# A change to a kernel

A Trainium2 kernel in Tile. Each change is traced through the code before it is run; then its result is given, and at the end why.

## The inputs

From the reference program:

~~~python
D_MODEL = 2048
BATCH = 1
SEQ = 256
DEPTH = 1
HEAD_DIM = 128
MIXER_HEADS = D_MODEL // 256
BRANCH_WIDTH = MIXER_HEADS * HEAD_DIM
N_BRANCHES = 3
FOX_HEADS = MIXER_HEADS
FOX_HEAD_DIM = HEAD_DIM
FOX_W = FOX_HEADS * FOX_HEAD_DIM
Q_BLOCK = 128
MLA_HEADS = MIXER_HEADS
MLA_Q_RANK = D_MODEL // 4
MLA_KV_RANK = D_MODEL // 4
MLA_NOPE_DIM = 128
MLA_ROPE_DIM = 64
MLA_V_DIM = 128
ROPE_THETA = 10000.0
GDN_HEADS = MIXER_HEADS
GDN_HEAD_DIM = HEAD_DIM
GDN_W = GDN_HEADS * GDN_HEAD_DIM
GDN_CONV = 4
GDN_CHUNK = 64
D_FF = 4 * D_MODEL
EPS = 1e-6
IN_SPLIT_SIZES = (FOX_W, FOX_W, FOX_W, FOX_HEADS,
                  MLA_Q_RANK, MLA_KV_RANK, MLA_ROPE_DIM,
                  3 * GDN_W, GDN_W, GDN_HEADS, GDN_HEADS,
                  N_BRANCHES * D_MODEL)
D_IN = sum(IN_SPLIT_SIZES)
kernel_name = 'hybrid_fox_mla_gdn_gated_parallel_block'
_drawn_inputs = setup_inputs
def setup_inputs(seed: int = 0) -> dict:
    key = jax.random.key(seed)
    ks = jax.random.split(key, 20)
    nrm = lambda k, shape, fan_in: jax.random.normal(k, shape, jnp.float32) * (fan_in ** -0.5)
    gain = lambda k, shape: 1.0 + 0.02 * jax.random.normal(k, shape, jnp.float32)
    dt = jnp.exp(jax.random.uniform(ks[10], (DEPTH, GDN_HEADS), jnp.float32,
                                    minval=math.log(1e-3), maxval=math.log(1e-1)))
    return {
        'x': jax.random.normal(ks[0], (BATCH, SEQ, D_MODEL), jnp.float32),
        'attn_norm': gain(ks[1], (DEPTH, D_MODEL)),
        'w_in': nrm(ks[2], (DEPTH, D_MODEL, D_IN), D_MODEL),
        'fox_fgate_bias': 2.0 + 0.5 * jax.random.normal(ks[3], (DEPTH, FOX_HEADS), jnp.float32),
        'mla_q_norm': gain(ks[4], (DEPTH, MLA_Q_RANK)),
        'mla_kv_norm': gain(ks[5], (DEPTH, MLA_KV_RANK)),
        'w_mla_uq': nrm(ks[6], (DEPTH, MLA_Q_RANK, MLA_HEADS, MLA_NOPE_DIM + MLA_ROPE_DIM), MLA_Q_RANK),
        'w_mla_ukv': nrm(ks[7], (DEPTH, MLA_KV_RANK, MLA_HEADS, MLA_NOPE_DIM + MLA_V_DIM), MLA_KV_RANK),
        'gdn_conv': nrm(ks[8], (DEPTH, GDN_CONV, 3 * GDN_W), GDN_CONV),
        'gdn_a_log': jnp.log(jax.random.uniform(ks[9], (DEPTH, GDN_HEADS), jnp.float32, minval=1.0, maxval=16.0)),
        'gdn_dt_bias': dt + jnp.log(-jnp.expm1(-dt)),
        'gdn_out_norm': gain(ks[11], (DEPTH, GDN_HEAD_DIM)),
        'w_branch': nrm(ks[12], (DEPTH, N_BRANCHES, BRANCH_WIDTH, D_MODEL), BRANCH_WIDTH),
        'w_out': nrm(ks[13], (DEPTH, D_MODEL, D_MODEL), D_MODEL),
        'mlp_norm': gain(ks[14], (DEPTH, D_MODEL)),
        'w_up': nrm(ks[15], (DEPTH, D_MODEL, D_FF), D_MODEL),
        'w_down': nrm(ks[16], (DEPTH, D_FF, D_MODEL), D_FF),
        'final_norm': gain(ks[17], (D_MODEL,)),
    }
def setup_inputs(seed=0):
    import zlib
    import numpy as np
    out = dict(_drawn_inputs(seed))
    spreads = {}
    factors = {'attn_norm': 4.028,
     'mla_q_norm': 24.116,
     'mla_kv_norm': 25.509,
     'gdn_out_norm': 21.669,
     'mlp_norm': 12.03,
     'final_norm': 22.374,
     'fox_fgate_bias': 2.991}
    for name, (base, spread) in spreads.items():
        noise = np.random.default_rng([zlib.crc32(name.encode()), seed]).standard_normal(out[name].shape)
        drawn = base * np.exp(spread * noise) if base else spread * noise
        out[name] = __import__('jax').numpy.asarray(drawn.astype(out[name].dtype))
    for name, factor in factors.items():
        out[name] = (out[name] * factor).astype(out[name].dtype)
    return out
~~~

## The kernel

This version passes the check below. Parts that the changes do not touch are left out, as marked.

~~~python
import math
from contextlib import ExitStack
import numpy as np
import concourse.bass as bass
import concourse.tile as tile
from concourse import mybir
from concourse._compat import with_exitstack
F32 = mybir.dt.float32
F32R = mybir.dt.float32r
I32 = mybir.dt.int32
AF = mybir.ActivationFunctionType
ALU = mybir.AluOpType
AX = mybir.AxisListType
P = 128
DM = 2048
S = 256
NH = 8
HD = 128
DFF = 8192
EPS = 1e-6
NEG = -1.0e30
C_FQ, C_FK, C_FV, C_FF = 0, 1024, 2048, 3072
C_CQ, C_CKV, C_KPE = 3080, 3592, 4104
C_GQKV, C_GZ, C_GB, C_GA, C_GATE = 4168, 7240, 8264, 8272, 8280
K_ID, K_U, K_MASK, K_M1, K_M2, K_COS, K_SIN, K_TI = 0, 128, 256, 512, 640, 768, 832, 896
K_W = K_TI + 512
def shape_constants():
# ... lines 28 to 32 left out
    b = j // 32
    c[:, K_M1:K_M1 + P] = (b[None, :] == b[:, None] + 1) & (b[:, None] % 2 == 0)
    c[:, K_M2:K_M2 + P] = (j[:, None] < 64) & (j[None, :] >= 64)
    inv = np.float32(10000.0) ** (-np.arange(0, 64, 2, dtype=np.float32) / np.float32(64))
    ang = np.arange(S, dtype=np.float32)[:, None] * inv[None, :].astype(np.float32)
# ... lines 38 to 46 left out
def decoder_kernel(ctx: ExitStack, tc: tile.TileContext, x, attn_norm, w_in, fox_fgate_bias, mla_q_norm,
# ... lines 48 to 50 left out
    V, A, PE, G = nc.vector, nc.scalar, nc.tensor, nc.gpsimd
    x, out = x[0], out[0]
    w_in, w_uq, w_ukv = w_in[0], w_mla_uq[0], w_mla_ukv[0]
    def pool(name, bufs, space=None):
        if space is None:
            return ctx.enter_context(tc.tile_pool(name=name, bufs=bufs))
        return ctx.enter_context(tc.tile_pool(name=name, bufs=bufs, space=space))
    cp = pool("cp", 1)
    wp = pool("wp", 4)
    mp = pool("mp", 14)
    tp = pool("tp", 3)
    sp = pool("sp", 1)
    pm = pool("pm", 4, bass.MemoryType.PSUM)
    px = pool("px", 4, bass.MemoryType.PSUM)
    dp = pool("dp", 1, bass.MemoryType.DRAM)
    cnt = [0]
    def nm(s):
        cnt[0] += 1
        return f"{s}_{cnt[0]}"
    def big(s, dt=F32, w=2048):
        return mp.tile([P, 2048], dt, tag="m8", name=nm(s))
    def t2(s="t2", dt=F32):
        return tp.tile([P, 512], dt, tag="t2", name=nm(s), bufs=6)
    def me(s):
        return tp.tile([P, 512], F32, tag="me", name=nm(s), bufs=3)
    def psx(s="px"):
        return px.tile([P, 512], F32, tag="px", name=nm(s))
    def small(shape, s="sm"):
        return sp.tile(shape, F32, tag=nm(s), name=nm(s))
    cst = cp.tile([P, K_W], F32, tag="cst", name="cst")
    nc.sync.dma_start(out=cst[:, 0:P], in_=consts[:, 0:P])
    ident = cst[:, K_ID:K_ID + P]
    U = cst[:, K_U:K_U + P]
    gv = cp.tile([40, P], F32, tag="gv", name="gv")
    for src, r, n in ((attn_norm, 0, 16), (mlp_norm, 16, 16), (mla_q_norm, 32, 4), (mla_kv_norm, 36, 4)):
        nc.gpsimd.dma_start(out=gv[r:r + n, :], in_=src[0].rearrange("(a p) -> a p", p=P))
    xs = [big(f"x{t}") for t in range(2)]
    for q in range(4):
        for t in range(2):
            nc.sync.dma_start(out=xs[t][:, q * 512:(q + 1) * 512], in_=x[t * P:(t + 1) * P, q * 512:(q + 1) * 512])
    nc.gpsimd.dma_start(out=cst[:, P:], in_=consts[:, P:])
    pst = psx()
    PE.transpose(pst[:, 0:40], gv, ident[0:40, 0:40])
    gcol = cp.tile([P, 40], F32, tag="gcol", name="gcol")
    V.tensor_copy(out=gcol, in_=pst[:, 0:40])
    def transpose_pair(src, ct0, kt0, g0, H, L):
        pv = psx("tr").rearrange("p (a b) -> p a b", a=2)
        for a in range(2):
            for t in range(2):
                PE.transpose(pv[:, a, t * P:(t + 1) * P], src(t, ct0 + a), ident)
        for a in range(2):
            g = gcol[:, g0 + a:g0 + a + 1]
            hh = H(kt0 + a)
            A.activation(out=hh, in_=pv[:, a, :], func=AF.Copy, scale=g)
            V.scalar_tensor_tensor(out=L(kt0 + a), in0=pv[:, a, :], scalar=g, in1=hh.bitcast(F32),
                                   op0=ALU.mult, op1=ALU.subtract)
    def hl_pair(s):
        h = [big(s + "H", F32R).rearrange("p (k t) -> p k t", t=S) for _ in range(2)]
        l = [big(s + "L", F32R).rearrange("p (k t) -> p k t", t=S) for _ in range(2)]
        return (lambda k: h[k // 8][:, k % 8, :]), (lambda k: l[k // 8][:, k % 8, :]), h, l
    uH, uL, _, _ = hl_pair("u")
    def rsqrt_(dst, src, n, s):
        yi = small([P, n], s + "i")
        y = small([P, n], s + "y")
        t = small([P, n], s + "t")
        V.tensor_scalar(out=yi.bitcast(I32), in0=src.bitcast(I32), scalar1=1, scalar2=None, op0=ALU.logical_shift_right)
        V.tensor_scalar(out=y.bitcast(I32), in0=yi.bitcast(I32), scalar1=-1, scalar2=0x5F3759DF, op0=ALU.mult, op1=ALU.add)
        for it in range(4):
            V.tensor_tensor(out=t, in0=y, in1=y, op=ALU.mult)
            V.tensor_tensor(out=t, in0=t, in1=src, op=ALU.mult)
            V.tensor_scalar(out=t, in0=t, scalar1=-0.5, scalar2=1.5, op0=ALU.mult, op1=ALU.add)
            V.tensor_tensor(out=dst if it == 3 else y, in0=y, in1=t, op=ALU.mult)
    for c in range(0, 16, 2):
        transpose_pair(lambda t, k: xs[t][:, k * P:(k + 1) * P], c, c, c, uH, uL)
    ssx = small([P, 2, 4], "ssx")
    for t in range(2):
        for q in range(4):
            j = t2("junk")
            A.activation(out=j, in_=xs[t][:, q * 512:(q + 1) * 512], func=AF.Square, accum_out=ssx[:, t, q:q + 1])
    def rstd_of(ss, parts, n, s):
        m = small([P, 2], s + "m")
        V.tensor_reduce(out=m, in_=ss, axis=AX.X, op=ALU.add)
        V.tensor_scalar(out=m, in0=m, scalar1=1.0 / n, scalar2=EPS, op0=ALU.mult, op1=ALU.add)
        r = small([P, 2], s + "r")
        rsqrt_(r, m, 2, s)
        return r
    rstd = rstd_of(ssx, 4, DM, "rx")
    CK = 2
    def gemm(lhsH, lhsL, W, row0, KT, blocks, evac):
        for bi, (c0, n) in enumerate(blocks):
            ps = [pm.tile([P, 512], F32, tag="mm", name=nm("mm")) for _ in range(2)]
            for kc in range(0, KT, CK):
                raw = wp.tile([P, CK, 512], F32, tag="raw", name=nm("raw"), bufs=4)
                r0 = row0 + kc * P
                nc.sync.dma_start(out=raw[:, :, :n], in_=W[r0:r0 + CK * P, c0:c0 + n].rearrange("(k p) n -> p k n", p=P))
                wh = wp.tile([P, CK, 512], F32R, tag="wh", name=nm("wh"))
                wl = wp.tile([P, CK, 512], F32R, tag="wl", name=nm("wl"))
                A.copy(out=wh[:, :, :n], in_=raw[:, :, :n])
                V.tensor_tensor(out=wl[:, :, :n], in0=raw[:, :, :n], in1=wh[:, :, :n].bitcast(F32), op=ALU.subtract)
                for kk in range(CK):
                    k = kc + kk
                    for t in range(2):
                        sl = slice(t * P, (t + 1) * P)
                        last = k == KT - 1
                        PE.matmul(ps[t][:, :n], lhsT=lhsH(k)[:, sl], rhs=wh[:, kk, :n], start=(k == 0), stop=False)
                        PE.matmul(ps[t][:, :n], lhsT=lhsH(k)[:, sl], rhs=wl[:, kk, :n], start=False, stop=False)
                        PE.matmul(ps[t][:, :n], lhsT=lhsL(k)[:, sl], rhs=wh[:, kk, :n], start=False, stop=last)
            for t in range(2):
                evac(bi, t, ps[t][:, :n])
    def split_blocks(c0, c1):
        k = -(-(c1 - c0) // 512)
        w = -(-(c1 - c0) // (4 * k)) * 4
        r = []
        while c0 < c1:
            r.append((c0, min(w, c1 - c0)))
            c0 += w
        return r
    evc = [0]
    def scaled_evac(o, i, t):
        evc[0] += 1
        if evc[0] % 2:
            A.activation(out=o, in_=i, func=AF.Copy, scale=rstd[:, t:t + 1])
        else:
            V.tensor_scalar(out=o, in0=i, scalar1=rstd[:, t:t + 1], scalar2=None, op0=ALU.mult)
    def ev_copy(o, i):
        evc[0] += 1
        if evc[0] % 2:
            A.copy(out=o, in_=i)
        else:
            V.tensor_copy(out=o, in_=i)
    cw_r = cp.tile([96, P], F32, tag="cw_r", name="cw_r")
    nc.gpsimd.dma_start(out=cw_r, in_=gdn_conv[0].rearrange("j (c p) -> (j c) p", p=P))
    pst = psx()
    PE.transpose(pst[:, 0:96], cw_r, ident[0:96, 0:96])
    cw = cp.tile([P, 96], F32, tag="cw", name="cw")
    V.tensor_copy(out=cw, in_=pst[:, 0:96])
    vec = cp.tile([P, 24 + HD], F32, tag="vec", name="vec")
    for src, o, n in ((gdn_dt_bias, 0, 8), (gdn_a_log, 8, 8), (fox_fgate_bias, 16, 8), (gdn_out_norm, 24, HD)):
        nc.gpsimd.dma_start(out=vec[:, o:o + n], in_=src.broadcast_to([P, n]))
    dtb, alog, fbias, onorm = vec[:, 0:8], vec[:, 8:16], vec[:, 16:24], vec[:, 24:24 + HD]
    def softplus_parts(z, n, s):
        ab = small([P, n], s + "a")
        V.scalar_tensor_tensor(out=ab, in0=z, scalar=-1.0, in1=z, op0=ALU.mult, op1=ALU.max)
# ... lines 194 to 196 left out
        V.tensor_scalar(out=d, in0=e, scalar1=2.0, scalar2=None, op0=ALU.add)
        V.reciprocal(out=d, in_=d)
        r = small([P, n], s + "r")
        V.tensor_tensor(out=r, in0=e, in1=d, op=ALU.mult)
        r2 = small([P, n], s + "q")
        V.tensor_tensor(out=r2, in0=r, in1=r, op=ALU.mult)
        p = small([P, n], s + "p")
        V.tensor_scalar(out=p, in0=r2, scalar1=2.0 / 17, scalar2=2.0 / 15, op0=ALU.mult, op1=ALU.add)
# ... lines 205 to 207 left out
        V.tensor_tensor(out=p, in0=p, in1=r, op=ALU.mult)
        return p, e
    ones = cp.tile([P, P], F32, tag="ones", name="ones")
    V.memset(ones, 1.0)
    def bc(ap, n):
        return ap.unsqueeze(2).broadcast_to(list(ap.shape) + [n])
    def attend(h, logits, bias, vtile, o):
        ps = psx("lg")
# ... lines 216 to 218 left out
        st = tp.tile([P, 6], F32, tag="st", name=nm("st"), bufs=6)
# ... lines 220 to 224 left out
        V.reciprocal(out=st[:, 4:6], in_=st[:, 2:4])
        for t in range(2):
            r = slice(0, P) if t == 0 else slice(P, 384)
            V.tensor_scalar(out=pp[:, r], in0=pp[:, r], scalar1=st[:, 4 + t:5 + t], scalar2=None, op0=ALU.mult)
        pt = psx("pT")
        for b in range(3):
            PE.transpose(pt[:, b * P:(b + 1) * P], pp[:, b * P:(b + 1) * P], ident)
        pT = t2("pT")[:, 0:384]
        ev_copy(pT, pt[:, 0:384])
        po = psx("po")
        hs = slice(h * P, (h + 1) * P)
        PE.matmul(po[:, 0:S], lhsT=vtile[:, 0, hs], rhs=pT[:, 0:S], start=True, stop=False)
        PE.matmul(po[:, P:S], lhsT=vtile[:, 1, hs], rhs=pT[:, S:384], start=False, stop=True)
        ev_copy(o[:, h, :], po[:, 0:S])
    lat = mp.tile([P, 2048], F32, tag="lat", name="lat", bufs=1).rearrange("p (t c) -> p t c", t=2)
    latk = sp.tile([P, 2, 72], F32, tag="latk", name="latk")
    blocks = split_blocks(C_FF, C_GQKV)
    def lat_evac(bi, t, ps):
        c0, n = blocks[bi]
        for a, b, d in ((C_FF, C_CQ, latk[:, t, 0:8]), (C_CQ, C_KPE, lat[:, t, :]), (C_KPE, C_GQKV, latk[:, t, 8:72])):
            lo, hi = max(a, c0), min(b, c0 + n)
            if lo < hi:
                scaled_evac(d[:, lo - a:hi - a], ps[:, lo - c0:hi - c0], t)
    gemm(uH, uL, w_in, 0, 16, blocks, lat_evac)
    def latent(off, gain0, s):
        ss = small([P, 2, 1], s + "ss")
        for t in range(2):
            j = t2("junk")
            A.activation(out=j, in_=lat[:, t, off:off + 512], func=AF.Square, accum_out=ss[:, t, :])
        r = rstd_of(ss, 1, 512, s)
        cn = [t2(s + "n") for _ in range(2)]
        for t in range(2):
            V.tensor_scalar(out=cn[t], in0=lat[:, t, off:off + 512], scalar1=r[:, t:t + 1], scalar2=None, op0=ALU.mult)
        HL = big("cHL", F32R).rearrange("p (a k t) -> p a k t", a=2, k=4)
        H, L = HL[:, 0], HL[:, 1]
        for c in range(0, 4, 2):
            transpose_pair(lambda t, k: cn[t][:, k * P:(k + 1) * P], c, c, gain0 + c, lambda k: H[:, k, :], lambda k: L[:, k, :])
        return H, L
    cos = cst[:, K_COS:K_COS + 64].rearrange("p (t j) -> p t j", t=2)
    sin = cst[:, K_SIN:K_SIN + 64].rearrange("p (t j) -> p t j", t=2)
    def load_split(src, n):
        r = []
        for k in range(2):
            raw = wp.tile([P, CK, 512], F32, tag="raw", name=nm("raw"), bufs=4)
            src(raw, k)
            wh = wp.tile([P, CK, 512], F32R, tag="wh", name=nm("wh"))
            wl = wp.tile([P, CK, 512], F32R, tag="wl", name=nm("wl"))
            A.copy(out=wh, in_=raw)
            V.tensor_tensor(out=wl, in0=raw, in1=wh.bitcast(F32), op=ALU.subtract)
            r.append((wh, wl))
        return r
    def by_token(w, H, L, t):
        ps = psx("bt")
        for k in range(4):
            wh, wl = w[k // 2]
            sl = slice(t * P, (t + 1) * P)
            PE.matmul(ps, lhsT=H[:, k, sl], rhs=wh[:, k % 2, :], start=(k == 0), stop=False)
            PE.matmul(ps, lhsT=H[:, k, sl], rhs=wl[:, k % 2, :], start=False, stop=False)
            PE.matmul(ps, lhsT=L[:, k, sl], rhs=wh[:, k % 2, :], start=False, stop=(k == 3))
        return ps
    def by_feature(w, H, L, dst, scale):
        for a in range(2):
            ps = psx("bf").rearrange("p (a t) -> p a t", a=2)
            for b in range(2):
                cs = slice((2 * a + b) * P, (2 * a + b + 1) * P)
                for k in range(4):
                    wh, wl = w[k // 2]
                    PE.matmul(ps[:, b, :], lhsT=wh[:, k % 2, cs], rhs=H[:, k, :], start=(k == 0), stop=False)
                    PE.matmul(ps[:, b, :], lhsT=wh[:, k % 2, cs], rhs=L[:, k, :], start=False, stop=False)
                    PE.matmul(ps[:, b, :], lhsT=wl[:, k % 2, cs], rhs=H[:, k, :], start=False, stop=(k == 3))
            evc[0] += 1
            if scale == 1.0:
                ev_copy(dst[:, 2 * a:2 * a + 2, :], ps)
            else:
                A.activation(out=dst[:, 2 * a:2 * a + 2, :], in_=ps, func=AF.Copy, scale=scale)
    def w_rows(w, k, h0, h1, d0, d1):
        return w[k * S:(k + 1) * S, h0:h1, d0:d1].rearrange("(k p) h d -> p k h d", p=P)
    def load_heads(w, h0, h1, d0, d1):
        def f(raw, k):
            d = raw.rearrange("p k (h d) -> p k h d", h=h1 - h0)
            for kk in range(2):
                r0 = k * S + kk * P
                nc.sync.dma_start(out=d[:, kk], in_=w[r0:r0 + P, h0:h1, d0:d1])
        return load_split(f, 512)
    def rope(dst, src, t, nh):
        c = cos[:, t, :].unsqueeze(1).broadcast_to([P, nh, 32])
        s = sin[:, t, :].unsqueeze(1).broadcast_to([P, nh, 32])
        a, b = (z.rearrange("p (h j) -> p h j", j=32)[:, 0:nh, :] for z in (lambda q: (q[:, 0:256], q[:, 256:512]))(t2("ro")))
        x1, x2 = src[:, :, 0:32], src[:, :, 32:64]
        V.tensor_tensor(out=a, in0=x1, in1=c, op=ALU.mult)
        V.tensor_tensor(out=b, in0=x2, in1=s, op=ALU.mult)
        V.tensor_tensor(out=dst[:, :, 0:32], in0=a, in1=b, op=ALU.subtract)
        a, b = (z.rearrange("p (h j) -> p h j", j=32)[:, 0:nh, :] for z in (lambda q: (q[:, 0:256], q[:, 256:512]))(t2("ro")))
        V.tensor_tensor(out=a, in0=x2, in1=c, op=ALU.mult)
        V.tensor_tensor(out=b, in0=x1, in1=s, op=ALU.mult)
        V.tensor_tensor(out=dst[:, :, 32:64], in0=a, in1=b, op=ALU.add)
# ... lines 321 to 323 left out
    def mla_prep():
        pk = psx("pk")
        for t in range(2):
            kr = tp.tile([P, 2, 64], F32, tag="kr", name=nm("kr"), bufs=2)
            rope(kr[:, 0:1, :], latk[:, t, 8:72].unsqueeze(1), t, 1)
            V.tensor_copy(out=kr[:, 1, :], in_=kr[:, 0, :])
            PE.transpose(pk[:, t * P:(t + 1) * P], kr.rearrange("p a b -> p (a b)"), ident)
        V.tensor_copy(out=kpT, in_=pk[:, 0:S])
        return latent(512, 36, "kv"), latent(0, 32, "cq")
# ... lines 333 to 358 left out
            def logits(ps):
                r = slice(64 * (h % 2), 64 * (h % 2) + 64)
                PE.matmul(ps[:, 0:P], lhsT=qnT[:, h, 0:P], rhs=knT[:, h, 0:P], start=True, stop=False)
                PE.matmul(ps[:, 0:P], lhsT=qpT[r, h // 2, 0:P], rhs=kpT[r, 0:P], start=False, stop=True)
                PE.matmul(ps[:, P:384], lhsT=qnT[:, h, P:], rhs=knT[:, h, :], start=True, stop=False)
                PE.matmul(ps[:, P:384], lhsT=qpT[r, h // 2, P:], rhs=kpT[r, :], start=False, stop=True)
# ... lines 365 to 369 left out
    def fox_evac_at(b0):
        return lambda bi, t, ps: fox_evac(bi + b0, t, ps)
    def fox_evac(bi, t, ps):
        if bi >= 4:
            scaled_evac(fv[:, t, (bi - 4) * 512:(bi - 3) * 512], ps, t)
# ... lines 375 to 385 left out
    def fox_decay():
# ... lines 387 to 392 left out
        V.scalar_tensor_tensor(out=nl, in0=zf, scalar=0.0, in1=lp, op0=ALU.max, op1=ALU.add)
# ... lines 394 to 397 left out
        V.tensor_copy(out=ncum, in_=pc[:, 0:16])
        pr = psx("fr")
        PE.transpose(pr[0:16, 0:P], ncum, ident)
        rT = sp.tile([16, P], F32, tag="frT", name="frT")
        V.tensor_scalar(out=rT, in0=pr[0:16, 0:P], scalar1=-1.0, scalar2=None, op0=ALU.mult)
        fd = dp.tile([8, 2, P], F32, tag="fd", name="fd")
# ... lines 404 to 408 left out
    def fox():
        ncum, rows = fox_decay()
        o = big("of").rearrange("p (h t) -> p h t", t=S)
        for h in range(NH):
            def logits(ps):
                PE.matmul(ps[:, 0:P], lhsT=fqT[:, h, 0:P], rhs=fkT[:, h, 0:P], start=True, stop=True)
                PE.matmul(ps[:, P:384], lhsT=fqT[:, h, P:], rhs=fkT[:, h, :], start=True, stop=True)
            def bias(t):
                n = P if t == 0 else S
                b = t2("fb")[:, 0:n]
                V.scalar_tensor_tensor(out=b, in0=rows[:, h, 0:n], scalar=ncum[:, t * 8 + h:t * 8 + h + 1],
                                       in1=(cst[:, K_MASK + P:K_MASK + S] if t == 0 else cst[:, K_MASK:K_MASK + S]),
                                       op0=ALU.add, op1=ALU.add)
                return b
            attend(h, logits, bias, fv, o)
        return o
    kq = [big("kq").rearrange("p (h w t) -> p h w t", h=4, w=2) for _ in range(2)]
    vtok = big("vtok").rearrange("p (t c) -> p t c", t=2)
    gx = {}
    def gqkv_evac(bi, t, ps):
        e = me("gq")
        scaled_evac(e, ps, t)
        gx[t] = e
        if t == 0:
            return
        for a in range(2):
            pt = psx("cv").rearrange("p (a b) -> p a b", a=2)
            y = t2("y").rearrange("p (a b) -> p a b", a=2)
            for b in range(2):
                c = 2 * a + b
                for tt in range(2):
                    PE.transpose(pt[:, b, tt * P:(tt + 1) * P], gx[tt][:, c * P:(c + 1) * P], ident)
                ct = bi * 4 + c
                A.activation(out=y[:, b, :], in_=pt[:, b, :], func=AF.Copy, scale=cw[:, 72 + ct:73 + ct])
                for d in range(1, 4):
                    V.scalar_tensor_tensor(out=y[:, b, d:], in0=pt[:, b, 0:S - d],
                                           scalar=cw[:, (3 - d) * 24 + ct:(3 - d) * 24 + ct + 1],
                                           in1=y[:, b, d:], op0=ALU.mult, op1=ALU.add)
            ct = bi * 4 + 2 * a
            if ct < 16:
                h = ct % 8
                A.activation(out=kq[h // 4][:, h % 4:h % 4 + 2, 1 - ct // 8, :], in_=y, func=AF.Silu)
            else:
                h = ct - 16
                A.activation(out=y, in_=y, func=AF.Silu)
                pb = psx("vb").rearrange("p (t b d) -> p t b d", t=2, b=2)
                for tt in range(2):
                    for b in range(2):
                        PE.transpose(pb[:, tt, b, :], y[:, b, tt * P:(tt + 1) * P], ident)
                ev_copy(vtok[:, :, h * P:(h + 2) * P], pb.rearrange("p t b d -> p t (b d)"))
    zg = big("zg").rearrange("p (t c) -> p t c", t=2)
    gba = small([P, 2, 16], "gba")
    def gz_evac_at(blocks):
        def f(bi, t, ps):
            c0, n = blocks[bi]
            z0, z1 = c0 - C_GZ, min(c0 + n, C_GB) - C_GZ
            A.activation(out=zg[:, t, z0:z1], in_=ps[:, 0:z1 - z0], func=AF.Silu, scale=rstd[:, t:t + 1])
            if c0 + n > C_GB:
                V.tensor_scalar(out=gba[:, t, :], in0=ps[:, z1 - z0:n], scalar1=rstd[:, t:t + 1], scalar2=None, op0=ALU.mult)
        return f
    zblocks = split_blocks(C_GZ, C_GATE)
    def gdn():
        V.tensor_tensor(out=zg.rearrange("p t (h d) -> p (t h) d", d=HD), in0=zg.rearrange("p t (h d) -> p (t h) d", d=HD),
                        in1=onorm.unsqueeze(1).broadcast_to([P, 16, HD]), op=ALU.mult)
        z = small([P, 2, 2, 8], "gz")
        V.tensor_tensor(out=z[:, 0], in0=gba[:, :, 8:16], in1=dtb.unsqueeze(1).broadcast_to([P, 2, 8]), op=ALU.add)
        V.tensor_copy(out=z[:, 1], in_=gba[:, :, 0:8])
        zf = z.rearrange("p a t h -> p (a t h)")
        lp, e = softplus_parts(zf, 32, "sg")
        ng = small([P, 16], "ng")
        V.scalar_tensor_tensor(out=ng, in0=zf[:, 0:16], scalar=0.0, in1=lp[:, 0:16], op0=ALU.max, op1=ALU.add)
        ea = small([P, 8], "ea")
        A.activation(out=ea, in_=alog, func=AF.Exp)
        gl = small([P, 2, 8], "gl")
        V.scalar_tensor_tensor(out=gl, in0=ng.rearrange("p (t h) -> p t h", t=2), scalar=-1.0,
                               in1=ea.unsqueeze(1).broadcast_to([P, 2, 8]), op0=ALU.mult, op1=ALU.mult)
        beta = small([P, 16], "beta")
        V.tensor_scalar(out=beta, in0=zf[:, 16:32], scalar1=0.0, scalar2=None, op0=ALU.min)
        A.activation(out=beta, in_=beta, func=AF.Exp)
        b1 = small([P, 16], "b1")
        V.tensor_scalar(out=b1, in0=e[:, 16:32], scalar1=1.0, scalar2=None, op0=ALU.add)
        V.reciprocal(out=b1, in_=b1)
        V.tensor_tensor(out=beta, in0=beta, in1=b1, op=ALU.mult)
        glf = gl.rearrange("p t h -> p (t h)")
        pc = psx("pc")
        PE.matmul(pc[:, 0:16], lhsT=U, rhs=glf, start=True, stop=True)
        PE.matmul(pc[:, 16:24], lhsT=ones, rhs=glf[:, 0:8], start=True, stop=True)
        gc = small([P, 24], "gc")
        V.tensor_copy(out=gc, in_=pc[:, 0:24])
        pr = psx("pr")
        PE.transpose(pr[0:16, 0:P], gc[:, 0:16], ident)
        gcT = sp.tile([16, P], F32, tag="gcT", name="gcT")
        V.tensor_copy(out=gcT, in_=pr[0:16, 0:P])
        gcd = dp.tile([16 * P], F32, tag="gcd", name="gcd")
        nc.gpsimd.dma_start(out=gcd.rearrange("(a b) -> a b", a=16), in_=gcT)
        E = big("E")
        nc.gpsimd.dma_start(out=E, in_=gcd.unsqueeze(0).broadcast_to([P, 16 * P]))
        Ev = E.rearrange("p (u i) -> p u i", u=16)
        for u in range(16):
            V.tensor_scalar(out=Ev[:, u, :], in0=Ev[:, u, :], scalar1=gc[:, u:u + 1], scalar2=0.0, op0=ALU.subtract, op1=ALU.min)
        A.activation(out=E, in_=E, func=AF.Exp)
        V.tensor_tensor(out=Ev, in0=Ev, in1=U.unsqueeze(1).broadcast_to([P, 16, P]), op=ALU.mult)
        ex = small([P, 16], "ex")
        V.tensor_tensor(out=ex[:, 0:8], in0=gc[:, 16:24], in1=gc[:, 0:8], op=ALU.subtract)
        V.tensor_copy(out=ex[:, 8:16], in_=gc[:, 8:16])
        A.activation(out=ex, in_=ex, func=AF.Exp)
        pn = psx("pn")
        for g in range(2):
            sq = big("sq").rearrange("p (h w t) -> p h w t", h=4, w=2)
            A.activation(out=sq, in_=kq[g], func=AF.Square)
            for h in range(4):
                for w in range(2):
                    for t in range(2):
                        c = w * 16 + t * 8 + g * 4 + h
                        PE.matmul(pn[:, c:c + 1], lhsT=sq[:, h, w, t * P:(t + 1) * P], rhs=ones[:, 0:1], start=True, stop=True)
        nrm = small([P, 32], "nrm")
        V.tensor_scalar(out=nrm, in0=pn[:, 0:32], scalar1=EPS, scalar2=None, op0=ALU.add)
        rn = small([P, 32], "rn")
        rsqrt_(rn, nrm, 32, "rn")
        nk = small([P, 16], "nk")
        V.tensor_tensor(out=nk, in0=nrm[:, 0:16], in1=rn[:, 0:16], op=ALU.mult)
        s = small([P, 16], "s")
        V.tensor_tensor(out=s, in0=rn[:, 0:16], in1=rn[:, 0:16], op=ALU.mult)
        V.tensor_tensor(out=s, in0=s, in1=beta, op=ALU.mult)
        ns = small([P, 16], "ns")
        V.tensor_scalar(out=ns, in0=s, scalar1=-1.0, scalar2=None, op0=ALU.mult)
        kS_ = big("kS").rearrange("p (a h d) -> p a h d", a=2, h=8)
        kt0, S1 = kS_[:, 0], kS_[:, 1]
        for g in range(2):
            pt = psx("k0").rearrange("p (h d) -> p h d", h=4)
            for h in range(4):
                PE.transpose(pt[:, h, :], kq[g][:, h, 0, 0:P], ident)
            ev_copy(kt0[:, 4 * g:4 * g + 4, :], pt)
        XT = Ev
        AT = big("AT").rearrange("p (u i) -> p u i", u=16)
        for t in range(2):
            for g in range(4):
                pg = psx("pg").rearrange("p (h w i) -> p h w i", h=2, w=2)
                for hh in range(2):
                    h = 2 * g + hh
                    kk = kq[h // 4]
                    PE.matmul(pg[:, hh], lhsT=kk[:, h % 4, 0, t * P:(t + 1) * P], rhs=kk[:, h % 4, :, t * P:(t + 1) * P], start=True, stop=True)
                u0 = t * 8 + 2 * g
                V.tensor_tensor(out=AT[:, u0:u0 + 2, :], in0=pg[:, :, 1, :], in1=Ev[:, u0:u0 + 2, :], op=ALU.mult)
                for hh in range(2):
                    V.scalar_tensor_tensor(out=XT[:, u0 + hh, :], in0=pg[:, hh, 0, :], scalar=ns[:, u0 + hh:u0 + hh + 1],
                                           in1=Ev[:, u0 + hh, :], op0=ALU.mult, op1=ALU.mult)
        nd = dp.tile([4, 16, 32, 32], F32, tag="nd", name="nd")
        for b in range(4):
            nc.gpsimd.dma_start(out=nd[b].rearrange("u j i -> j u i"), in_=XT[32 * b:32 * b + 32, :, 32 * b:32 * b + 32])
        NT = big("NT")
        Nb = NT[:, 0:1024].rearrange("p (j i) -> p j i", j=32)
        T = NT[:, 1024:1536].rearrange("p (c i) -> p c i", c=16)
        for hf in range(2):
            nc.gpsimd.dma_start(out=Nb[64 * hf:64 * hf + 64], in_=nd.rearrange("b u j i -> (b u) j i"))
        G.affine_select(out=Nb, in_=Nb, pattern=[[1, 32], [-1, 32]], compare_op=ALU.not_equal, fill=1.0, base=0, channel_multiplier=0)
        G.tensor_copy(out=T, in_=cst[:, K_TI:].rearrange("p (c i) -> p c i", c=16))
        tmp = t2("fs").rearrange("p (c j) -> p c j", c=16)
        for i in range(1, 32):
            V.tensor_tensor(out=tmp[:, :, 0:i + 1], in0=T[:, :, 0:i + 1],
                            in1=Nb[:, 0:i + 1, i].unsqueeze(1).broadcast_to([P, 16, i + 1]), op=ALU.mult)
            V.tensor_reduce(out=T[:, :, i], in_=tmp[:, :, 0:i + 1], axis=AX.X, op=ALU.add)
        td = dp.tile([P, 16, 32], F32, tag="td", name="td")
        nc.gpsimd.dma_start(out=td, in_=T)
        DT = big("DT")
        G.memset(DT, 0.0)
        DT = DT.rearrange("p (u i) -> p u i", u=16)
        tdv = td.rearrange("(f b u) c i -> f b c u i", f=2, b=4)
        for b in range(4):
            for f in range(2):
                r0 = 32 * b + 16 * f
                nc.gpsimd.dma_start(out=DT[r0:r0 + 16, :, 32 * b:32 * b + 32], in_=tdv[f, b])
        for g in range(4):
            us = slice(4 * g, 4 * g + 4)
            def quad(f, s):
                p = psx(s).rearrange("p (u i) -> p u i", u=4)
                for k in range(4):
                    f(p[:, k, :], 4 * g + k, k)
                return p
            def t4(s):
                return t2(s).rearrange("p (u i) -> p u i", u=4)
            def masked(off, s):
                o = t4(s)
                V.tensor_tensor(out=o, in0=XT[:, us, :], in1=cst[:, off:off + P].unsqueeze(1).broadcast_to([P, 4, P]), op=ALU.mult)
                return o
            p = quad(lambda o, u, k: PE.transpose(o, DT[:, u, :], ident), "pD")
            D = t4("D")
            ev_copy(D, p)
            O = masked(K_M1, "O1")
            p = quad(lambda o, u, k: PE.matmul(o, lhsT=O[:, k, :], rhs=D[:, k, :], start=True, stop=True), "pO")
            OD = t4("OD")
            ev_copy(OD, p)
            p = quad(lambda o, u, k: PE.matmul(o, lhsT=DT[:, u, :], rhs=OD[:, k, :], start=True, stop=True), "pD1")
            p2 = quad(lambda o, u, k: PE.matmul(o, lhsT=OD[:, k, :], rhs=DT[:, u, :], start=True, stop=True), "pD2")
            V.tensor_tensor(out=D, in0=D, in1=p, op=ALU.add)
            V.tensor_tensor(out=DT[:, us, :], in0=DT[:, us, :], in1=p2, op=ALU.add)
            O2 = masked(K_M2, "O2")
            p = quad(lambda o, u, k: PE.matmul(o, lhsT=O2[:, k, :], rhs=D[:, k, :], start=True, stop=True), "pO2")
            OD2 = t4("OD2")
            ev_copy(OD2, p)
            p2 = quad(lambda o, u, k: PE.matmul(o, lhsT=OD2[:, k, :], rhs=DT[:, u, :], start=True, stop=True), "pT")
            V.tensor_tensor(out=DT[:, us, :], in0=DT[:, us, :], in1=p2, op=ALU.add)
        R = vtok.rearrange("p t (h d) -> p (t h) d", d=HD)
        V.tensor_tensor(out=R, in0=R, in1=bc(nk, HD), op=ALU.mult)
        og = R
        def quad(f, s):
            p = psx(s).rearrange("p (u i) -> p u i", u=4)
            for k in range(4):
                f(p[:, k, :], k)
            return p
        for t in range(2):
            for g in range(2):
                u0 = t * 8 + 4 * g
                us = slice(u0, u0 + 4)
                if t == 1:
                    p = quad(lambda o, k: PE.matmul(o, lhsT=kq[g][:, k, 0, P:], rhs=S1[:, 4 * g + k, :], start=True, stop=True), "kS")
                    ks = t2("ks").rearrange("p (u d) -> p u d", u=4)
                    V.tensor_tensor(out=ks, in0=p, in1=bc(ex[:, u0:u0 + 4], P), op=ALU.mult)
                    V.tensor_tensor(out=R[:, us, :], in0=R[:, us, :], in1=ks, op=ALU.subtract)
                    p = quad(lambda o, k: PE.matmul(o, lhsT=kq[g][:, k, 1, P:], rhs=S1[:, 4 * g + k, :], start=True, stop=True), "qS")
                    qs = t2("qs").rearrange("p (u d) -> p u d", u=4)
                    V.tensor_tensor(out=qs, in0=p, in1=bc(ex[:, u0:u0 + 4], P), op=ALU.mult)
                p = quad(lambda o, k: PE.matmul(o, lhsT=DT[:, u0 + k, :], rhs=R[:, u0 + k, :], start=True, stop=True), "Y")
                vv = t2("vv").rearrange("p (u d) -> p u d", u=4)
                V.tensor_tensor(out=vv, in0=p, in1=bc(s[:, u0:u0 + 4], P), op=ALU.mult)
                p = quad(lambda o, k: PE.matmul(o, lhsT=AT[:, u0 + k, :], rhs=vv[:, k, :], start=True, stop=True), "oo")
                if t == 0:
                    ev_copy(og[:, us, :], p)
                    ve = t2("ve").rearrange("p (u d) -> p u d", u=4)
                    V.tensor_tensor(out=ve, in0=vv, in1=bc(ex[:, u0:u0 + 4], P), op=ALU.mult)
                    p = quad(lambda o, k: PE.matmul(o, lhsT=kt0[:, 4 * g + k, :], rhs=ve[:, k, :], start=True, stop=True), "S1")
                    ev_copy(S1[:, 4 * g:4 * g + 4, :], p)
                else:
                    V.tensor_tensor(out=og[:, us, :], in0=qs, in1=p, op=ALU.add)
        sq = AT
        ms = small([P, 16], "ms")
        A.activation(out=sq, in_=og, func=AF.Square)
        V.tensor_reduce(out=ms, in_=sq, axis=AX.X, op=ALU.add)
        c = small([P, 16], "c")
        V.tensor_scalar(out=c, in0=rn[:, 16:32], scalar1=HD ** -0.5, scalar2=None, op0=ALU.mult)
        V.tensor_tensor(out=ms, in0=ms, in1=c, op=ALU.mult)
        V.tensor_tensor(out=ms, in0=ms, in1=c, op=ALU.mult)
        V.tensor_scalar(out=ms, in0=ms, scalar1=1.0 / HD, scalar2=EPS, op0=ALU.mult, op1=ALU.add)
        f = small([P, 16], "f")
        rsqrt_(f, ms, 16, "f")
        V.tensor_tensor(out=f, in0=f, in1=c, op=ALU.mult)
        V.tensor_tensor(out=og, in0=og, in1=bc(f, HD), op=ALU.mult)
        V.tensor_tensor(out=og, in0=og, in1=zg.rearrange("p t (h d) -> p (t h) d", d=HD), op=ALU.mult)
        H = big("ogH", F32R).rearrange("p (h t) -> p h t", t=S)
        L = big("ogL", F32R).rearrange("p (h t) -> p h t", t=S)
        for t in range(2):
            for g in range(2):
                p = quad(lambda o, k: PE.transpose(o, og[:, t * 8 + 4 * g + k, :], ident), "oT")
                hh = H[:, 4 * g:4 * g + 4, t * P:(t + 1) * P]
                A.copy(out=hh, in_=p)
                V.tensor_tensor(out=L[:, 4 * g:4 * g + 4, t * P:(t + 1) * P], in0=p, in1=hh.bitcast(F32), op=ALU.subtract)
        return H, L
    gd = dp.tile([S, 3 * DM], F32, tag="gd", name="gd")
    def gates(b0, b1):
        def gate_evac(bi, t, ps):
            e = me("ge")
            scaled_evac(e, ps, t)
            nc.gpsimd.dma_start(out=gd[t * P:(t + 1) * P, (b0 + bi) * 512:(b0 + bi + 1) * 512], in_=e)
        gemm(uH, uL, w_in, 0, 16, [(C_GATE + i * 512, 512) for i in range(b0, b1)], gate_evac)
    fox_cols = [(i * 512, 512) for i in range(6)]
    prep = mla_prep()
    gemm(uH, uL, w_in, 0, 16, fox_cols[0:1], fox_evac_at(0))
    o_mla = mla(*prep)
    gemm(uH, uL, w_in, 0, 16, fox_cols[1:], fox_evac_at(1))
    o_fox = fox()
    gemm(uH, uL, w_in, 0, 16, zblocks, gz_evac_at(zblocks))
    gemm(uH, uL, w_in, 0, 16, [(C_GQKV + i * 512, 512) for i in range(6)], gqkv_evac)
    o_gdn = gdn()
    gates(0, 12)
    def split_o(o, s):
        H = big(s + "H", F32R).rearrange("p (h t) -> p h t", t=S)
        L = big(s + "L", F32R).rearrange("p (h t) -> p h t", t=S)
        A.copy(out=H, in_=o)
        V.tensor_tensor(out=L, in0=o, in1=H.bitcast(F32), op=ALU.subtract)
        return H, L
    oH, oL = zip(split_o(o_fox, "of"), split_o(o_mla, "om"), o_gdn)
    def to_hl(src, H, L, n, t):
        pt = psx("hl").rearrange("p (a t) -> p a t", a=4)
        for a in range(4):
            PE.transpose(pt[:, a, :], src[:, a * P:(a + 1) * P], ident)
        r = slice((n % 2) * 4, (n % 2) * 4 + 4)
        c = slice(t * P, (t + 1) * P)
        h = H[n // 2][:, r, c]
        A.copy(out=h, in_=pt)
        V.tensor_tensor(out=L[n // 2][:, r, c], in0=pt, in1=h.bitcast(F32), op=ALU.subtract)
    mH, mL, mHt, mLt = hl_pair("m")
    for n in range(4):
        acc = [t2("acc") for _ in range(2)]
        for b in range(3):
            def evac(bi, t, ps, b=b, n=n, acc=acc):
                g = t2("gate")
                nc.gpsimd.dma_start(out=g, in_=gd[t * P:(t + 1) * P, b * DM + n * 512:b * DM + (n + 1) * 512])
                A.activation(out=g, in_=g, func=AF.Sigmoid)
                if b == 0:
                    V.tensor_tensor(out=acc[t], in0=ps, in1=g, op=ALU.mult)
                else:
                    V.tensor_tensor(out=g, in0=ps, in1=g, op=ALU.mult)
                    V.tensor_tensor(out=acc[t], in0=acc[t], in1=g, op=ALU.add)
                if b == 2:
                    to_hl(acc[t], mHt, mLt, n, t)
            gemm(lambda k, b=b: oH[b][:, k, :], lambda k, b=b: oL[b][:, k, :], w_branch[0, b], 0, 8, [(n * 512, 512)], evac)
    x2 = [big(f"xx{t}") for t in range(2)]
    for t in range(2):
        nc.gpsimd.dma_start(out=x2[t], in_=x[t * P:(t + 1) * P, :])
    hH, hL, hHt, hLt = hl_pair("h")
    ss2 = small([P, 2, 4], "ss2")
    def out_evac(n, t, ps):
        xb = x2[t][:, n * 512:(n + 1) * 512]
        V.tensor_tensor(out=xb, in0=ps, in1=xb, op=ALU.add)
        j = t2("junk")
        A.activation(out=j, in_=xb, func=AF.Square, accum_out=ss2[:, t, n:n + 1])
        if t == 1:
            for a in range(0, 4, 2):
                transpose_pair(lambda tt, k: x2[tt][:, k * P:(k + 1) * P], n * 4 + a, n * 4 + a, 16 + n * 4 + a, hH, hL)
# ... lines 728 to 730 left out
    V.tensor_tensor(out=r2s, in0=r2, in1=r2, op=ALU.mult)
# ... lines 732 to 736 left out
        def up_evac(n, t, ps):
            r = t2("r")
            A.activation(out=r, in_=ps, func=AF.Relu)
            V.tensor_tensor(out=r, in0=r, in1=r, op=ALU.mult)
            to_hl(r, dHt, dLt, n, t)
        gemm(hH, hL, w_up[0], 0, 16, [(c * 2048 + n * 512, 512) for n in range(4)], up_evac)
        def down_evac(n, t, ps):
            xb = x2[t][:, n * 512:(n + 1) * 512]
            V.scalar_tensor_tensor(out=xb, in0=ps, scalar=r2s[:, t:t + 1], in1=xb, op0=ALU.mult, op1=ALU.add)
            if c == 3:
                j = t2("junk")
                A.activation(out=j, in_=xb, func=AF.Square, accum_out=ss3[:, t, n:n + 1])
# ... lines 749 to 755 left out
_INS = ['x', 'attn_norm', 'w_in', 'fox_fgate_bias', 'mla_q_norm', 'mla_kv_norm', 'w_mla_uq', 'w_mla_ukv',
        'gdn_conv', 'gdn_a_log', 'gdn_dt_bias', 'gdn_out_norm', 'w_branch', 'w_out', 'mlp_norm', 'w_up',
        'w_down', 'final_norm']
def kernel(**inputs):
# ... lines 760 to 764 left out
    for name, a in given:
        a = np.ascontiguousarray(a)
        arrays[f"in_{name}_dram"] = a
        args.append(nc.dram_tensor(f"in_{name}_dram", a.shape, mybir.dt.from_np(a.dtype), kind="ExternalInput").ap())
    args.append(nc.dram_tensor("out_0_dram", (1, S, DM), F32, kind="ExternalOutput").ap())
# ... lines 770 to 774 left out
~~~

## The check

Each version is built for the chip and then run in the instruction-level simulator with its race detector on. The run must end, and the outputs must be finite and agree with the reference within bounds. A version can fail by a data race, a semaphore race, a deadlock, NaN or inf, wrong values, a read of memory that it has not written, or a refusal by the build. The simulator fills memory that was never written with NaN and refuses most reads of bytes that still belong to an earlier tile. Tile gives a tile its slot at its first write; tiles of one tag take their slots in the order in which the code first writes them, while other ready work may be reordered; a deadlock over slots is found when the kernel is built.

## Change 1, to the kernel above

~~~diff
--- before.py
+++ after.py
@@ -70,7 +70,7 @@
     def big(s, dt=F32, w=2048):
         return mp.tile([P, 2048], dt, tag="m8", name=nm(s))
     def t2(s="t2", dt=F32):
-        return tp.tile([P, 512], dt, tag="t2", name=nm(s), bufs=6)
+        return tp.tile([P, 512], dt, tag="t2", name=nm(s), bufs=8)
     def me(s):
         return tp.tile([P, 512], F32, tag="me", name=nm(s), bufs=3)
     def psx(s="px"):
@@ -143,8 +143,8 @@
                 raw = wp.tile([P, CK, 512], F32, tag="raw", name=nm("raw"), bufs=4)
                 r0 = row0 + kc * P
                 nc.sync.dma_start(out=raw[:, :, :n], in_=W[r0:r0 + CK * P, c0:c0 + n].rearrange("(k p) n -> p k n", p=P))
-                wh = wp.tile([P, CK, 512], F32R, tag="wh", name=nm("wh"))
-                wl = wp.tile([P, CK, 512], F32R, tag="wl", name=nm("wl"))
+                wh = wp.tile([P, CK, 512], F32R, tag="wh", name=nm("wh"), bufs=3)
+                wl = wp.tile([P, CK, 512], F32R, tag="wl", name=nm("wl"), bufs=3)
                 A.copy(out=wh[:, :, :n], in_=raw[:, :, :n])
                 V.tensor_tensor(out=wl[:, :, :n], in0=raw[:, :, :n], in1=wh[:, :, :n].bitcast(F32), op=ALU.subtract)
                 for kk in range(CK):
@@ -267,8 +267,8 @@
         for k in range(2):
             raw = wp.tile([P, CK, 512], F32, tag="raw", name=nm("raw"), bufs=4)
             src(raw, k)
-            wh = wp.tile([P, CK, 512], F32R, tag="wh", name=nm("wh"))
-            wl = wp.tile([P, CK, 512], F32R, tag="wl", name=nm("wl"))
+            wh = wp.tile([P, CK, 512], F32R, tag="wh", name=nm("wh"), bufs=3)
+            wl = wp.tile([P, CK, 512], F32R, tag="wl", name=nm("wl"), bufs=3)
             A.copy(out=wh, in_=raw)
             V.tensor_tensor(out=wl, in0=raw, in1=wh.bitcast(F32), op=ALU.subtract)
             r.append((wh, wl))
@@ -512,6 +512,7 @@
         V.tensor_tensor(out=ex[:, 0:8], in0=gc[:, 16:24], in1=gc[:, 0:8], op=ALU.subtract)
         V.tensor_copy(out=ex[:, 8:16], in_=gc[:, 8:16])
         A.activation(out=ex, in_=ex, func=AF.Exp)
+        yield
         pn = psx("pn")
         for g in range(2):
             sq = big("sq").rearrange("p (h w t) -> p h w t", h=4, w=2)
@@ -578,36 +579,33 @@
             for f in range(2):
                 r0 = 32 * b + 16 * f
                 nc.gpsimd.dma_start(out=DT[r0:r0 + 16, :, 32 * b:32 * b + 32], in_=tdv[f, b])
-        for g in range(4):
-            us = slice(4 * g, 4 * g + 4)
-            def quad(f, s):
+        def quads(f, s):
+            r = []
+            for g in range(4):
                 p = psx(s).rearrange("p (u i) -> p u i", u=4)
                 for k in range(4):
-                    f(p[:, k, :], 4 * g + k, k)
-                return p
-            def t4(s):
-                return t2(s).rearrange("p (u i) -> p u i", u=4)
-            def masked(off, s):
-                o = t4(s)
-                V.tensor_tensor(out=o, in0=XT[:, us, :], in1=cst[:, off:off + P].unsqueeze(1).broadcast_to([P, 4, P]), op=ALU.mult)
-                return o
-            p = quad(lambda o, u, k: PE.transpose(o, DT[:, u, :], ident), "pD")
-            D = t4("D")
-            ev_copy(D, p)
-            O = masked(K_M1, "O1")
-            p = quad(lambda o, u, k: PE.matmul(o, lhsT=O[:, k, :], rhs=D[:, k, :], start=True, stop=True), "pO")
-            OD = t4("OD")
-            ev_copy(OD, p)
-            p = quad(lambda o, u, k: PE.matmul(o, lhsT=DT[:, u, :], rhs=OD[:, k, :], start=True, stop=True), "pD1")
-            p2 = quad(lambda o, u, k: PE.matmul(o, lhsT=OD[:, k, :], rhs=DT[:, u, :], start=True, stop=True), "pD2")
-            V.tensor_tensor(out=D, in0=D, in1=p, op=ALU.add)
-            V.tensor_tensor(out=DT[:, us, :], in0=DT[:, us, :], in1=p2, op=ALU.add)
-            O2 = masked(K_M2, "O2")
-            p = quad(lambda o, u, k: PE.matmul(o, lhsT=O2[:, k, :], rhs=D[:, k, :], start=True, stop=True), "pO2")
-            OD2 = t4("OD2")
-            ev_copy(OD2, p)
-            p2 = quad(lambda o, u, k: PE.matmul(o, lhsT=OD2[:, k, :], rhs=DT[:, u, :], start=True, stop=True), "pT")
-            V.tensor_tensor(out=DT[:, us, :], in0=DT[:, us, :], in1=p2, op=ALU.add)
+                    f(p[:, k, :], 4 * g + k)
+                r.append(p)
+            return r
+        def b16(s):
+            return big(s).rearrange("p (u i) -> p u i", u=16)
+        def us(g):
+            return slice(4 * g, 4 * g + 4)
+        D, OD = b16("D"), b16("OD")
+        O = mp.tile([P, 2048], F32, tag="lat", name="O", bufs=1).rearrange("p (u i) -> p u i", u=16)
+        for g, p in enumerate(quads(lambda o, u: PE.transpose(o, DT[:, u, :], ident), "pD")):
+            ev_copy(D[:, us(g), :], p)
+        for off in (K_M1, K_M2):
+            for g in range(4):
+                V.tensor_tensor(out=O[:, us(g), :], in0=XT[:, us(g), :], in1=cst[:, off:off + P].unsqueeze(1).broadcast_to([P, 4, P]), op=ALU.mult)
+            for g, p in enumerate(quads(lambda o, u: PE.matmul(o, lhsT=O[:, u, :], rhs=D[:, u, :], start=True, stop=True), "pO")):
+                ev_copy(OD[:, us(g), :], p)
+            if off == K_M1:
+                for g, p in enumerate(quads(lambda o, u: PE.matmul(o, lhsT=DT[:, u, :], rhs=OD[:, u, :], start=True, stop=True), "pD1")):
+                    V.tensor_tensor(out=D[:, us(g), :], in0=D[:, us(g), :], in1=p, op=ALU.add)
+            for g, p in enumerate(quads(lambda o, u: PE.matmul(o, lhsT=OD[:, u, :], rhs=DT[:, u, :], start=True, stop=True), "pD2")):
+                V.tensor_tensor(out=DT[:, us(g), :], in0=DT[:, us(g), :], in1=p, op=ALU.add)
+        yield
         R = vtok.rearrange("p t (h d) -> p (t h) d", d=HD)
         V.tensor_tensor(out=R, in0=R, in1=bc(nk, HD), op=ALU.mult)
         og = R
@@ -616,30 +614,37 @@
             for k in range(4):
                 f(p[:, k, :], k)
             return p
-        for t in range(2):
-            for g in range(2):
-                u0 = t * 8 + 4 * g
-                us = slice(u0, u0 + 4)
-                if t == 1:
+        def q4(s):
+            return t2(s).rearrange("p (u d) -> p u d", u=4)
+        for t in range(2):
+            qs, vv = {}, {}
+            gu = [(g, t * 8 + 4 * g, slice(t * 8 + 4 * g, t * 8 + 4 * g + 4)) for g in range(2)]
+            if t == 1:
+                for g, u0, u in gu:
                     p = quad(lambda o, k: PE.matmul(o, lhsT=kq[g][:, k, 0, P:], rhs=S1[:, 4 * g + k, :], start=True, stop=True), "kS")
-                    ks = t2("ks").rearrange("p (u d) -> p u d", u=4)
-                    V.tensor_tensor(out=ks, in0=p, in1=bc(ex[:, u0:u0 + 4], P), op=ALU.mult)
-                    V.tensor_tensor(out=R[:, us, :], in0=R[:, us, :], in1=ks, op=ALU.subtract)
-                    p = quad(lambda o, k: PE.matmul(o, lhsT=kq[g][:, k, 1, P:], rhs=S1[:, 4 * g + k, :], start=True, stop=True), "qS")
-                    qs = t2("qs").rearrange("p (u d) -> p u d", u=4)
-                    V.tensor_tensor(out=qs, in0=p, in1=bc(ex[:, u0:u0 + 4], P), op=ALU.mult)
+                    ks = q4("ks")
+                    V.tensor_tensor(out=ks, in0=p, in1=bc(ex[:, u], P), op=ALU.mult)
+                    V.tensor_tensor(out=R[:, u, :], in0=R[:, u, :], in1=ks, op=ALU.subtract)
+            for g, u0, u in gu:
                 p = quad(lambda o, k: PE.matmul(o, lhsT=DT[:, u0 + k, :], rhs=R[:, u0 + k, :], start=True, stop=True), "Y")
-                vv = t2("vv").rearrange("p (u d) -> p u d", u=4)
-                V.tensor_tensor(out=vv, in0=p, in1=bc(s[:, u0:u0 + 4], P), op=ALU.mult)
-                p = quad(lambda o, k: PE.matmul(o, lhsT=AT[:, u0 + k, :], rhs=vv[:, k, :], start=True, stop=True), "oo")
-                if t == 0:
-                    ev_copy(og[:, us, :], p)
-                    ve = t2("ve").rearrange("p (u d) -> p u d", u=4)
-                    V.tensor_tensor(out=ve, in0=vv, in1=bc(ex[:, u0:u0 + 4], P), op=ALU.mult)
+                vv[g] = q4("vv")
+                V.tensor_tensor(out=vv[g], in0=p, in1=bc(s[:, u], P), op=ALU.mult)
+            if t == 0:
+                for g, u0, u in gu:
+                    ve = q4("ve")
+                    V.tensor_tensor(out=ve, in0=vv[g], in1=bc(ex[:, u], P), op=ALU.mult)
                     p = quad(lambda o, k: PE.matmul(o, lhsT=kt0[:, 4 * g + k, :], rhs=ve[:, k, :], start=True, stop=True), "S1")
                     ev_copy(S1[:, 4 * g:4 * g + 4, :], p)
+            for g, u0, u in gu:
+                if t == 1:
+                    p = quad(lambda o, k: PE.matmul(o, lhsT=kq[g][:, k, 1, P:], rhs=S1[:, 4 * g + k, :], start=True, stop=True), "qS")
+                    qs = q4("qs")
+                    V.tensor_tensor(out=qs, in0=p, in1=bc(ex[:, u], P), op=ALU.mult)
+                p = quad(lambda o, k: PE.matmul(o, lhsT=AT[:, u0 + k, :], rhs=vv[g][:, k, :], start=True, stop=True), "oo")
+                if t == 0:
+                    ev_copy(og[:, u, :], p)
                 else:
-                    V.tensor_tensor(out=og[:, us, :], in0=qs, in1=p, op=ALU.add)
+                    V.tensor_tensor(out=og[:, u, :], in0=qs, in1=p, op=ALU.add)
         sq = AT
         ms = small([P, 16], "ms")
         A.activation(out=sq, in_=og, func=AF.Square)
@@ -662,7 +667,8 @@
                 hh = H[:, 4 * g:4 * g + 4, t * P:(t + 1) * P]
                 A.copy(out=hh, in_=p)
                 V.tensor_tensor(out=L[:, 4 * g:4 * g + 4, t * P:(t + 1) * P], in0=p, in1=hh.bitcast(F32), op=ALU.subtract)
-        return H, L
+        o_gdn.extend((H, L))
+        yield
     gd = dp.tile([S, 3 * DM], F32, tag="gd", name="gd")
     def gates(b0, b1):
         def gate_evac(bi, t, ps):
@@ -670,6 +676,7 @@
             scaled_evac(e, ps, t)
             nc.gpsimd.dma_start(out=gd[t * P:(t + 1) * P, (b0 + bi) * 512:(b0 + bi + 1) * 512], in_=e)
         gemm(uH, uL, w_in, 0, 16, [(C_GATE + i * 512, 512) for i in range(b0, b1)], gate_evac)
+    g_cols = [(C_GQKV + i * 512, 512) for i in range(6)]
     fox_cols = [(i * 512, 512) for i in range(6)]
     prep = mla_prep()
     gemm(uH, uL, w_in, 0, 16, fox_cols[0:1], fox_evac_at(0))
@@ -677,8 +684,13 @@
     gemm(uH, uL, w_in, 0, 16, fox_cols[1:], fox_evac_at(1))
     o_fox = fox()
     gemm(uH, uL, w_in, 0, 16, zblocks, gz_evac_at(zblocks))
-    gemm(uH, uL, w_in, 0, 16, [(C_GQKV + i * 512, 512) for i in range(6)], gqkv_evac)
-    o_gdn = gdn()
+    o_gdn = []
+    delta = gdn()
+    next(delta)
+    gemm(uH, uL, w_in, 0, 16, g_cols[0:4], lambda bi, t, ps: gqkv_evac(bi, t, ps))
+    next(delta)
+    gemm(uH, uL, w_in, 0, 16, g_cols[4:6], lambda bi, t, ps: gqkv_evac(bi + 4, t, ps))
+    next(delta)
     gates(0, 12)
     def split_o(o, s):
         H = big(s + "H", F32R).rearrange("p (h t) -> p h t", t=S)
~~~

### Trace

1. The hunks in order.
- `t2`: 6 slots become 8, of 2 KiB each.
- `gemm` and `load_split`: tags `wh` and `wl` take 3 slots instead of 4, of 4 KiB each.
- `gdn` becomes a generator, with a `yield` after `ex`.
- The block inverse: per-group `t2` tiles become `D`, `OD` (tag `m8`, 14 slots) and `O` (tag `lat`, 1 slot); `quads` opens four `px` banks at a time.
- A second `yield`, then the recurrence reordered with `q4`, `vv`, `gu`.
- `return H, L` becomes `o_gdn.extend((H, L))` and a third `yield`.
- The call site: `next(delta)` before, between and after the split qkv gemm, with `bi + 4` in the second part.

2. Space. `t2` adds 2 × 2 = 4 KiB. `wh` and `wl` each lose one 2 × 512 × 4 = 4 KiB slot, 8 KiB together. `D` and `OD` go into existing slots, and `O` has lat's shape. The net is minus 4 KiB per partition.

3. Do three `wh` slots suffice? In `gemm`, chunk 0 takes slot 0, chunk 2 slot 1, chunk 4 slot 2, and chunk 6 waits for chunk 0's matmuls, which come earlier in code. In `load_split`, two tiles live at once; a following load needs slot 2, then the slot of the first pair's first tile, freed by that pair's matmuls. The body of `mla` is left out, so whether it ever holds two loads at once cannot be read here. The printed sites all say 3.

4. Generator flow. `delta = gdn()` runs nothing. The three `next` calls stop at the yields after `ex`, after the last `DT` update, and after `extend`. `o_gdn = []` is bound before the first `next`, and `zip(split_o(...), split_o(...), o_gdn)` sees three two-element items. Part 1 reads `zg` and `gba`, written by the preceding zblocks gemm, plus `dtb`, `alog`, `onorm`, `U`, `ones`. It does not read `kq` or `vtok`.

5. Does part 2 read only what columns 0 to 3 wrote? With `ct = bi * 4 + 2 * a`, `bi` 0 to 3 gives ct 0 to 14, so all of both `kq` tiles is written: ct 0–7 the w=1 half, ct 8–15 the w=0 half. Part 2 reads `kq`, `gc`, `ex`, `E`, `beta`. `vtok` is first read at `R = vtok.rearrange`, after the second yield. The second gemm passes `bi + 4`, giving ct 16 to 22 and h = 0 to 6 in pairs, so all eight heads of `vtok` are written. Closed.

6. Slots of `m8` in part 2. Held until later code: uH 2, uL 2 (gates), o_mla (taken as one m8 tile, since its allocation is left out), o_fox, zg, kq 2: nine. `vtok` has no slot yet. E, written in part 1, is held too (10); first writes follow as two `sq`, which return, kS (11), AT (12), NT (13), DT (14). `D` needs one more: NT is finished once `nc.gpsimd.dma_start(out=td, in_=T)` has read it, and that precedes the DT work. `D` takes NT's slot. Held: 9 + E, kS, AT, DT, D = 14.

7. `OD` would be the fifteenth. Is that a deadlock? The only tile among these that could end without `OD` is E, read as `XT`. Its last reads are the four masks of the second trip, `V.tensor_tensor(out=O[:, us(g), :], in0=XT[:, us(g), :]...` with `K_M2`. They stand later in code than the first `ev_copy(OD[...], p)`, so it must be checked whether they depend on it.
- They write `O`, which already owns the `lat` slot, and read `XT` and `cst`.
- Their hazard is against the first trip's `pO` matmuls, which read `O`.
- `quads` writes all four `pO` groups into the four `px` slots before any evacuation, so those sixteen matmuls need only `D`, `O` and four free banks. The `pD` banks are freed by the copies into `D`.
So the second masks become ready with no write to `OD`. Work that is ready may be scheduled while the first write of `OD` waits for a slot. After the four masks E has no accessor left, its slot is released, and `OD` takes it. Order within the tag stays D, OD. The cycle does not close, although this relies on the reordering.

8. Is the early second mask correct? The first trip's matmuls have read `O` before it is overwritten, because Tile tracks that hazard. Later uses of `O` are only the second trip's `pO`. Nothing after the inverse reads `XT`.

9. After `OD`: 9 + kS, AT, DT, D, OD = 14. `vtok` comes next in the tag order and takes the slot of D (last read by the second `pO`) or OD (last read by the second `pD2`). Neither waits for `vtok`. In part 3, 10 + kS, AT, DT = 13; ogH is 14th and ogL takes kS or DT after their last matmuls. Their reads precede the H and L writes in code. Closed.

10. Earlier, E is written before `kq`: u 4, o_mla, o_fox, zg, E, kq 2 = 10, plus at most the ending fox tiles (fqT, fkT, fv and perhaps rows): at most 14, and those four end with fox. No cycle.

11. The `lat` slot: the printed readers of `lat` are `latent(512, ...)` and `latent(0, ...)`, finished in `mla_prep`. `O` is first written in part 2 and its 2048 columns are filled by four masks of 512 before each `pO`.

12. Arithmetic of the inverse. `pD1` and `pD2` both use the old `DT`; D's add precedes the `pD2` matmuls, which read `OD` and `DT` only. All four `pD2` groups are computed before the `DT` adds in code, and each group touches only its own u. On the second trip `pO` uses the updated D, and DT gains OD2ᵀ·DT, as in the removed code. Every matmul column range has start and stop both true, so groups in one bank do not accumulate across one another.

13. The recurrence. For t = 0, `Y` reads R[u] before `og[:, u]` (the same bytes) is overwritten; both `vv` tiles remain while `ve` and S1 are made. For t = 1, `kS` reads S1 after both groups wrote it, R is corrected before `Y`, and `qS` moves next to `oo`. At most two `vv` plus a few of `ks`, `ve`, `qs` are in use, under 8. `og` is written after `Y` for that group. The name `qs`, first a dict, is rebound before use. `s` is the small tile, since `quad`'s parameter shadows it only inside.

14. PSUM: 4 `pm` + 4 `px` one-bank slots fill 8. `quads` opens exactly four `px`, each with a consumer that follows; with code order in the tag, the transposes of the second qkv gemm come after part 2's banks. GpSimd gets no PSUM operand, as the Trainium skill requires. Vector adds such as `in0=D..., in1=p` have one PSUM input, within the PSUM page's limit.

15. Weighing. No read precedes its write and the sums are unchanged. The riskiest point is the first write of `OD` with 14 slots held; it closes because the `K_M2` masks depend only on `pO`'s reads of `O`, so E can end first. Should the scheduler not pass that work, the failure would be a slot deadlock at build. The forecast is a pass, with deadlock the main alternative.

Verdict before the run: it passes the check (chance of passing: 71 in 100).

### Result

The version passed the check.

## Why change 1 passed

A near version deadlocked:

~~~text
DeadlockException: Deadlock detected!
Tile gq_919_4609 (needed by I-4610, InstTensorScalarPtr from kernel.py::174) is waiting for a slot of tag 'me' of pool 'tp' (bufs=3); all of that tag's slots are held by gq_884_4415, gq_885_4417, gq_918_4607.
Tile mm_997_4968 (needed by I-4978, InstMatmult from kernel.py::155) is waiting for a slot of tag 'mm' of pool 'pm' (bufs=4); all of that tag's slots are held by mm_893_4462, mm_968_4815, mm_969_4816, mm_996_4967.
Tile wh_1008_5025 (needed by I-5027, InstTensorCopy from kernel.py::148) is waiting for a slot of tag 'wh' of pool 'wp' (bufs=3); all of that tag's slots are held by wh_1002_4989, wh_1005_5007, wh_999_4971.
[cut]
~~~

From that version to this one:

~~~diff
--- before.py
+++ after.py
@@ -592,5 +592,6 @@
         def us(g):
             return slice(4 * g, 4 * g + 4)
-        D, OD, O = b16("D"), b16("OD"), b16("O")
+        D, OD = b16("D"), b16("OD")
+        O = mp.tile([P, 2048], F32, tag="lat", name="O", bufs=1).rearrange("p (u i) -> p u i", u=16)
         for g, p in enumerate(quads(lambda o, u: PE.transpose(o, DT[:, u, :], ident), "pD")):
             ev_copy(D[:, us(g), :], p)
~~~

The narrowest point is tag `m8`, 14 slots. When the inverse starts, uH 2, uL 2, `o_mla` (taken as one tile; its allocation is left out), `o_fox`, `zg` and `kq` 2 make nine; `E`, `kS`, `AT`, `DT` make 13, and `D`, in the slot `NT` gave back, makes 14. The line that saves the build is `O = mp.tile([P, 2048], F32, tag="lat", name="O", bufs=1)`: the masks write `O` without an `m8` slot.

`OD` still needs a slot, and only `E` can end. Its last readers, the `K_M2` masks, wait for the first `pO` matmuls to finish reading `O`, not for `OD`; once they run, `E` ends and `OD` takes its slot.

With `O` from `b16("O")`, `O` itself is the fifteenth. `E` ends only after masks that must write `O`, so nothing frees a slot. The rule, slots at first write and in code order within a tag, comes from the check. The message is cut and prints no `m8` line; its waits on `me`, `mm` and `wh` are likely the jam behind it, as the `gq` tiles of the later `g_cols[4:6]` gemm are read by transposes whose `cv` banks queue in tag `px` behind the `pO` banks, whose first write waits for `O`. The build stopped, so that version gives no program.

On a chip. No chip run of this version is shown, and a pass in the simulator leaves that open.

The trace in hindsight. The forecast was right. Step 7 decided it: `OD` waits for `E`, and the `K_M2` masks can finish without `OD`. One statement is false but harmless: step 5 says that part 2 reads `gc` and `ex`, but `gc` is last read in part 1 and `ex` is next read in part 3. The counts recompute: nine held tiles, 14 with `D`, 14 again after `E` gives way to `OD`, 13 before `ogH`, and minus 4 KiB of space. The pass settles the doubt in step 7 about the scheduler passing ready work. Step 3 rested on the left-out `mla`, step 6 on one `m8` tile for `o_mla`, step 10 on a guessed bound for the fox tiles; the pass shows no deadlock there, not the exact counts.

To carry over. When per-group tiles become whole tiles in a nearly full tag, list the holders at each first write and check whether the last reader of some holder can run without the tile that waits. A scratch tile written by that last reader must not need the same full tag.
